# A change to a kernel

A Trainium2 kernel in Tile. Each change is traced through the code before it is run; then its result is given, and at the end why.

## The inputs

From the reference program:

~~~python
D_MODEL = 1024
BATCH = 1
SEQ = 512
DEPTH = 1
D_CONV = D_MODEL // 2
CONV_WIDTH = 31
GROUP_DIM = 64
N_HEADS = 8
N_KV_HEADS = 2
HEAD_DIM = 64
D_ATTN = N_HEADS * HEAD_DIM
D_KV = N_KV_HEADS * HEAD_DIM
WINDOW = 128
BLOCK = 128
D_IN = 2 * D_CONV + D_ATTN + 2 * D_KV
N_GROUPS = 4
EXPERTS_PER_GROUP = 8
N_EXPERTS = N_GROUPS * EXPERTS_PER_GROUP
TOP_K = 2
D_EXPERT = D_MODEL // 4
ALPHA = (2.0 * DEPTH) ** 0.25
BETA = (8.0 * DEPTH) ** -0.25
EPS = 1e-5
NEG_INF = -1e30
kernel_name = "hymba_conformer_swa_sink_hmoe_deepnorm_adaln"
_drawn_inputs = setup_inputs
def setup_inputs(seed: int = 0) -> dict:
    key = jax.random.key(seed)
    ks = jax.random.split(key, 32)
    L, D = DEPTH, D_MODEL
    nrm = lambda k, shp, s: jax.random.normal(k, shp, jnp.float32) * s
    col_scale = jnp.concatenate([
        jnp.full((2 * D_CONV,), BETA), jnp.ones((D_ATTN + D_KV,)), jnp.full((D_KV,), BETA)])
    return {
        "x": nrm(ks[0], (BATCH, SEQ, D), 1.0),
        "c": nrm(ks[1], (BATCH, D), 1.0),
        "w_ada": nrm(ks[2], (L, D, 6 * D), 0.5 * D ** -0.5),
        "b_ada": nrm(ks[3], (L, 6 * D), 0.02),
        "w_in": nrm(ks[4], (L, D, D_IN), D ** -0.5) * col_scale,
        "b_in": nrm(ks[5], (L, D_IN), 0.02),
        "conv_w": nrm(ks[6], (L, CONV_WIDTH, D_CONV), CONV_WIDTH ** -0.5),
        "conv_b": nrm(ks[7], (L, D_CONV), 0.02),
        "conv_ln_g": 1.0 + nrm(ks[8], (L, D_CONV), 0.02),
        "conv_ln_b": nrm(ks[9], (L, D_CONV), 0.02),
        "conv_out_g": 1.0 + nrm(ks[10], (L, D_CONV), 0.02),
        "sinks": nrm(ks[11], (L, N_HEADS), 0.5),
        "attn_out_g": 1.0 + nrm(ks[12], (L, D_ATTN), 0.02),
        "w_out": nrm(ks[13], (L, D_CONV + D_ATTN, D), (D_CONV + D_ATTN) ** -0.5 * BETA),
        "b_out": nrm(ks[14], (L, D), 0.02),
        "ln1_g": 1.0 + nrm(ks[15], (L, D), 0.02),
        "ln1_b": nrm(ks[16], (L, D), 0.02),
        "w_router_group": nrm(ks[17], (L, D, N_GROUPS), D ** -0.5),
        "b_router_group": nrm(ks[18], (L, N_GROUPS), 0.01),
        "w_router_expert": nrm(ks[19], (L, D, N_EXPERTS), D ** -0.5),
        "b_router_expert": nrm(ks[20], (L, N_EXPERTS), 0.01),
        "w_gate": nrm(ks[21], (L, N_EXPERTS, D, D_EXPERT), D ** -0.5 * BETA),
        "w_up": nrm(ks[22], (L, N_EXPERTS, D, D_EXPERT), D ** -0.5 * BETA),
        "w_down": nrm(ks[23], (L, N_EXPERTS, D_EXPERT, D), D_EXPERT ** -0.5 * BETA),
        "ln2_g": 1.0 + nrm(ks[24], (L, D), 0.02),
        "ln2_b": nrm(ks[25], (L, D), 0.02),
    }
def setup_inputs(seed=0):
    import zlib
    import numpy as np
    out = dict(_drawn_inputs(seed))
    spreads = {}
    factors = {'b_ada': 4.806,
     'b_in': 5.545,
     'conv_b': 7.882,
     'conv_ln_g': 8.0,
     'conv_ln_b': 8.0,
     'conv_out_g': 8.0,
     'sinks': 8.0,
     'attn_out_g': 8.0,
     'b_out': 8.0,
     'ln1_g': 2.848,
     'ln1_b': 2.85,
     'w_router_group': 4.556,
     'b_router_group': 8.0,
     'w_router_expert': 4.519,
     'b_router_expert': 8.0,
     'w_gate': 4.15,
     'w_up': 3.991,
     'w_down': 4.012,
     'ln2_g': 2.859,
     'ln2_b': 2.806}
    for name, (base, spread) in spreads.items():
        noise = np.random.default_rng([zlib.crc32(name.encode()), seed]).standard_normal(out[name].shape)
        drawn = base * np.exp(spread * noise) if base else spread * noise
        out[name] = __import__('jax').numpy.asarray(drawn.astype(out[name].dtype))
    for name, factor in factors.items():
        out[name] = (out[name] * factor).astype(out[name].dtype)
    return out
~~~

## The kernel

This version passes the check below. Parts that the changes do not touch are left out, as marked.

~~~python
from contextlib import ExitStack
import concourse.bass as bass
import concourse.tile as tile
from concourse import mybir
from concourse.masks import make_identity
from concourse._compat import with_exitstack
F32 = mybir.dt.float32
F32R = mybir.dt.float32r
BF = mybir.dt.bfloat16
I32 = mybir.dt.int32
U32 = mybir.dt.uint32
AF = mybir.ActivationFunctionType
ALU = mybir.AluOpType
ET = mybir.EngineType
AX = mybir.AxisListType
P = 128
SEQ = 512
D = 1024
NB = 4
KD = 8
NE = 32
FE = 256
DC = 512
TAPS = 31
ALPHA = 2.0 ** 0.25
EPS = 1e-5
BIGN = -1e30
NOSLOT = 4096.0
@with_exitstack
def hymba_block(ctx, tc, x, c, w_ada, b_ada, w_in, b_in, conv_w, conv_b, conv_ln_g, conv_ln_b,
# ... lines 31 to 35 left out
    w_gate, w_up, w_down = w_gate[0], w_up[0], w_down[0]
    dbg = dbg or {}
    def pool(name, bufs=1, **kw):
        return ctx.enter_context(tc.tile_pool(name=name, bufs=bufs, **kw))
    cst = pool("cst")
    ringW = pool("ringW", NRW)
# ... lines 42 to 44 left out
    ps = ps1.enter_context(tc.tile_pool(name="ps", bufs=1, space=bass.MemoryType.PSUM))
    mid = ExitStack()
    pm_ = mid.enter_context(tc.tile_pool(name="mid", bufs=1))
    p1 = ExitStack()
    ph = p1.enter_context(tc.tile_pool(name="ph", bufs=1, side="right"))
    pc1 = p1.enter_context(tc.tile_pool(name="cst1", bufs=1, side="right"))
    inp = ExitStack()
    pi = inp.enter_context(tc.tile_pool(name="inp", bufs=1, side="right"))
    def psA(name):
        return ps.tile([P, 512], F32, tag="A", name=name, bufs=4)
    def psB(name):
        return ps.tile([P, 512], F32, tag="B", name=name, bufs=2)
    def pstp(name):
        return ps.tile([P, 512], F32, tag="tp", name=name, bufs=2)
    def w4(name, dt=F32):
        return pr.tile([P, D], dt, tag="w4", name=name, bufs=4)
    def k2(name, dt=F32):
        return ph.tile([P, 512], dt, tag="k2", name=name, bufs=3)
    def bcast(ap, n):
        return bass.AP(tensor=ap.tensor, offset=ap.offset, ap=[[0, n]] + [list(a) for a in ap.ap])
    V, S, T, G = nc.vector, nc.scalar, nc.tensor, nc.gpsimd
    class Ring:
        def __init__(self, pl, n):
            self.pl, self.n, self.todo, self.out, self.end = pl, n, [], 0, 0
        def push(self, key, load):
            self.todo.append((key, load))
            self.pump()
        def pump(self):
            while self.todo and self.out < self.end + self.n:
                key, load = self.todo.pop(0)
                ck[key] = self.pl.tile([P, 2048], F32, tag="ck", name="ck_" + "_".join(map(str, key)))
                load(ck[key])
                self.out += 1
        def done(self, n=1):
            self.end += n
            self.pump()
    ck = {}
    RW, RS = Ring(ringW, NRW), Ring(ringS, NRS)
# ... lines 83 to 85 left out
    xacc = cst.tile([P, NB, D], F32, name="xacc")
# ... lines 87 to 94 left out
    def later_load(dst, src):
        small_loads.append((dst, src))
    def some(n):
        for _ in range(min(n, len(small_loads))):
            nc.sync.dma_start(*small_loads.pop(0))
    def stage_rows(key, src, n):
        r = nrow[0]
        rows[key] = r
        nrow[0] += n
        later_load(stg[r:r + n, :], src)
# ... lines 105 to 117 left out
    bm = pc1.tile([P, 2, 512], F32, tag="bm", name="bm")
# ... lines 119 to 121 left out
    sinkb = pc1.tile([P, 8], F32, name="sinkb")
    later_load(sinkb, bcast(sinks[0], P))
    brb = pc1.tile([P, 40], F32, name="brb")
# ... lines 125 to 127 left out
    wr = pc1.tile([P, KD, 40], F32, name="wr")
# ... lines 129 to 131 left out
    l1g = cst.tile([P, KD], F32, name="l1g")
    later_load(l1g, ln1_g[0].rearrange("(p k) -> p k", k=KD))
    l1b = cst.tile([P, KD], F32, name="l1b")
    later_load(l1b, ln1_b[0].rearrange("(p k) -> p k", k=KD))
    def load_ada0(a, i):
        def go(t):
            src = w_ada[2 * i * P:2 * (i + 1) * P, 0:2048].rearrange("(kk p) (v h n) -> p kk v h n", kk=2, v=2, h=2)
            tv = t.rearrange("p (kk v n) -> p kk v n", kk=2, v=2)
            for kk in range(2):
                nc.sync.dma_start(tv[:, kk], src[:, kk, :, a, :])
        return go
    def load_in(c0, c1=None):
        def go(t):
            tv = t.rearrange("p (k c) -> p k c", k=KD)
            if c1 is None:
                nc.sync.dma_start(tv, w_in[:, c0:c0 + 256].rearrange("(k p) c -> p k c", p=P))
            else:
                for s, c_ in enumerate((c0, c1)):
                    nc.sync.dma_start(tv[:, :, s * P:(s + 1) * P], w_in[:, c_:c_ + P].rearrange("(k p) c -> p k c", p=P))
        return go
    def load_ada(s, k):
        return lambda t: nc.sync.dma_start(t, w_ada[k * P:(k + 1) * P, s * 2048:(s + 1) * 2048])
    for i in range(4):
        RS.push(("a0", 0, i), load_ada0(0, i))
# ... lines 156 to 171 left out
    ident = cst.tile([P, P], F32, name="ident")
    make_identity(nc, ident)
    identb = pc1.tile([P, P], BF, name="identb")
    G.tensor_copy(identb, ident)
    sel = pc1.tile([P, 2], F32, name="sel")
    V.tensor_add(sel, ident[:, 0:64:32], ident[:, 64:128:32])
    bd = pc1.tile([P, P], F32, name="bd")
# ... lines 179 to 181 left out
    on512 = pc1.tile([P, P], F32, name="on512")
    V.memset(on512, 1.0 / DC)
    onesb = cst.tile([P, P], BF, name="onesb")
    V.memset(onesb, 1.0)
    triu = cst.tile([P, P], BF, name="triu")
    G.affine_select(out=triu, in_=onesb, pattern=[[1, P]], compare_op=ALU.is_gt, fill=0.0,
                    base=0, channel_multiplier=-1)
    maskf = k2("maskf")[:, 0:256]
    V.memset(maskf, 0.0)
    G.affine_select(out=maskf[:, 0:128], in_=maskf[:, 0:128], pattern=[[1, P]],
                    compare_op=ALU.is_gt, fill=BIGN, base=0, channel_multiplier=-1)
    G.affine_select(out=maskf[:, 128:256], in_=maskf[:, 128:256], pattern=[[-1, P]],
                    compare_op=ALU.is_ge, fill=BIGN, base=0, channel_multiplier=1)
    maskb = pc1.tile([P, 256], BF, name="maskb")
    G.tensor_copy(maskb, maskf)
    iota1 = cst.tile([P, 512], F32, name="iota1")
    G.iota(iota1, pattern=[[1, 512]], base=0, channel_multiplier=0, allow_small_or_imprecise_dtypes=True)
    iota0 = cst.tile([P, 32], F32, name="iota0")
    G.iota(iota0, pattern=[[1, 32]], base=0, channel_multiplier=0, allow_small_or_imprecise_dtypes=True)
    epst = cst.tile([P, 1], F32, name="epst")
    V.memset(epst, EPS)
    mhalf = cst.tile([P, 1], F32, name="mhalf")
    V.memset(mhalf, -0.5)
    s4 = cst.tile([P, NB, 2, 4], F32, name="s4")
    V.memset(s4, 1.0)
    for k in range(2):
        G.iota(s4[:, :, k, 0], pattern=[[P, NB]], base=1, channel_multiplier=1, allow_small_or_imprecise_dtypes=True)
    tp = pstp("tp_stc")
    T.transpose(tp[:, 0:24], stc, ident[0:24, 0:24])
    colc = pc1.tile([P, 24], F32, name="colc")
    V.tensor_copy(colc, tp[:, 0:24])
    sil = pc1.tile([P, KD], F32, name="sil")
    S.activation(sil, colc[:, 0:KD], AF.Silu)
    crep = pc1.tile([P, KD, 32], F32, name="crep")
    V.tensor_copy(crep, sil[:, :, None].to_broadcast([P, KD, 32]))
    bsc1 = pc1.tile([P, KD], F32, name="bsc1")
    V.tensor_scalar(bsc1, colc[:, 16:24], 1.0, None, op0=ALU.add)
    col = pc1.tile([P, 64], F32, name="col")
    cw = pc1.tile([P, NB, 32], F32, name="cw")
    def C(key, i=0, n=1):
        r = rows[key] + i
        return col[:, r:r + n]
    def columns():
        tp = pstp("tp_stg")
        T.transpose(tp[:, 0:64], stg, ident[0:64, 0:64])
        V.tensor_copy(col, tp[:, 0:64])
        tp = pstp("tp_cw")
        for g in range(4):
            T.transpose(tp[:, g * 32:g * 32 + TAPS], cws[:, g * P:(g + 1) * P], ident[:TAPS, :TAPS])
        V.tensor_copy(cw[:, :, 0:TAPS], tp[:, :P].rearrange("p (g t) -> p g t", t=32)[:, :, 0:TAPS])
    xT = ph.tile([P, KD, SEQ], F32, tag="b16", name="xT", bufs=1)
    def x_t(k):
        tp = pstp("tp_x")
        for b in range(NB):
            T.transpose(tp[:, b * P:(b + 1) * P], xacc[:, b, k * P:(k + 1) * P], ident)
        (V.tensor_copy if k % 2 else S.copy)(xT[:, k, :], tp)
    def ada0(acc, a, i):
        t = ck["a0", a, i].rearrange("p (kk v n) -> p kk v n", kk=2, v=2)
        for kk in range(2):
            for v in range(2):
                j = 2 * kk + v
                T.matmul(acc[j * 32:(j + 1) * 32, :], crep[:, 2 * i + kk, :], t[:, kk, v, :], start=i == 0,
                         stop=i == 3, tile_position=(0, j * 32))
        RS.done()
    sh1 = pc1.tile([P, KD], F32, name="sh1")
    sc1 = pc1.tile([P, KD], F32, name="sc1")
    def finish0(acc, a):
        ms = k2("ms0")
        V.tensor_copy(ms, acc)
        pc = pstp("pc0")[:, 0:8]
        for q in range(4):
            T.matmul(pc[:, 2 * q:2 * q + 2], ms[:, q * P:(q + 1) * P], sel, start=True, stop=True)
        pv = pc.rearrange("p (q v) -> p v q", v=2)
        ks = slice(4 * a, 4 * a + 4)
        V.tensor_add(sc1[:, ks], pv[:, 1, :], bsc1[:, ks])
        V.tensor_add(sh1[:, ks], pv[:, 0, :], colc[:, 8 + 4 * a:12 + 4 * a])
    hh = pi.tile([P, KD, SEQ], F32R, name="hh")
    hl = pi.tile([P, KD, SEQ], F32R, name="hl")
    def h_hi(k):
        S.activation(hh[:, k, :], xT[:, k, :], AF.Identity, bias=sh1[:, k:k + 1], scale=sc1[:, k:k + 1])
    def h_lo(k):
        V.tensor_scalar(xT[:, k, :], xT[:, k, :], sc1[:, k:k + 1], sh1[:, k:k + 1], op0=ALU.mult, op1=ALU.add)
        V.tensor_sub(hl[:, k, :], xT[:, k, :], hh[:, k, :].bitcast(F32))
    vp = pm_.tile([P, 4, 30 + SEQ], F32, name="vp")
    V.memset(vp[:, :, 0:30], 0.0)
    kT = pm_.tile([P, SEQ], F32, name="kT")
    vt = pm_.tile([P, NB, P], F32, name="vt")
    units = []
    def src_u(g, half):
        return lambda: [ck["u", g].rearrange("p (k c) -> p k c", k=KD)[:, :, half * P:(half + 1) * P]]
    def src_q(j):
        return lambda: [ck["q", s].rearrange("p (k c) -> p k c", k=KD)[:, :, j * 64:(j + 1) * 64] for s in range(2)]
    def src_kv(half):
        return lambda: [ck["kv",].rearrange("p (k c) -> p k c", k=KD)[:, :, half * P:(half + 1) * P]]
    def split(u, a):
        srcs = units[u][1]()
        hi, lo = [pi.tile([P, 512], F32R, tag="w2", name=n, bufs=8).rearrange("p (k c) -> p k c", k=4)
                  for n in ("whi", "wlo")]
        w = P // len(srcs)
        for i, src in enumerate(srcs):
            cs = slice(i * w, (i + 1) * w)
            S.activation(hi[:, :, cs], src[:, 4 * a:4 * a + 4, :], AF.Copy)
            V.tensor_sub(lo[:, :, cs], src[:, 4 * a:4 * a + 4, :], hi[:, :, cs].bitcast(F32))
        return hi, lo
    def mm(acc, w, a):
        hi, lo = w
        for i, (l, r) in enumerate(((hi, hh), (lo, hh), (hi, hl))):
            for k in range(4):
                T.matmul(acc, l[:, k, :], r[:, 4 * a + k, :], start=a == 0 and i == 0 and k == 0,
                         stop=a == 1 and i == 2 and k == 3)
    vtaps, ptaps = [], []
    def conv_groups(gs):
        yps = {}
        def v(g, j):
            if j == 0:
                V.tensor_scalar(y[:, g, :], vp[:, g, 0:SEQ], cw[:, g, 0:1], C("cb", g), op0=ALU.mult, op1=ALU.add)
            else:
                V.scalar_tensor_tensor(y[:, g, :], vp[:, g, j:j + SEQ], cw[:, g, j:j + 1], y[:, g, :],
                                       op0=ALU.mult, op1=ALU.add)
        def p(g, j):
            if j == 1:
                yps[g] = pm_.tile([P, SEQ], F32, tag="yp", name="yp", bufs=2)
                S.activation(yps[g], vp[:, g, j:j + SEQ], AF.Copy, scale=cw[:, g, j:j + 1])
                return
            t = pm_.tile([P, SEQ], F32, tag="yt", name="yt", bufs=2)
            S.activation(t, vp[:, g, j:j + SEQ], AF.Copy, scale=cw[:, g, j:j + 1])
            G.tensor_tensor(yps[g], yps[g], t, op=ALU.add)
        def m(g):
            G.tensor_tensor(y[:, g, :], y[:, g, :], yps[g], op=ALU.add)
        vs = [0] + list(range(NPT + 1, TAPS))
        vtaps.extend(lambda g=g, j=j: v(g, j) for j in vs for g in gs)
        ptaps.extend(lambda g=g, j=j: p(g, j) for j in range(1, NPT + 1) for g in gs)
        ptaps.extend(lambda g=g: m(g) for g in gs)
    def fill(nv, np_):
        for lst, n in ((vtaps, nv), (ptaps, np_)):
            for _ in range(min(n, len(lst))):
                lst.pop(0)()
    held = {}
    def post_ua(g, acc):
        held[g] = acc
    def post_ub(g, acc):
        sg = pm_.tile([P, 512], F32, tag="sg", name="sg", bufs=2)
        S.activation(sg, acc, AF.Sigmoid, bias=C("bu", 4 + g))
        V.scalar_tensor_tensor(vp[:, g, 30:], held[g], C("bu", g), sg, op0=ALU.add, op1=ALU.mult)
        if g % 2:
            conv_groups((g - 1, g))
        RW.done()
    def post_q(j, acc):
        S.activation(qT[:, j, :], acc, AF.Identity, bias=C("bq", j))
        if j == 3:
            RW.done(2)
    def post_k(acc):
        S.activation(kT, acc, AF.Identity, bias=C("bkv", 0))
    def post_v(acc):
        vT = pm_.tile([P, 512], F32, tag="sg", name="vT", bufs=2)
        S.activation(vT, acc, AF.Identity, bias=C("bkv", 1))
        tp = pstp("tp_v")
        for b in range(NB):
            T.transpose(tp[:, b * P:(b + 1) * P], vT[:, b * P:(b + 1) * P], ident)
        V.tensor_copy(vt.rearrange("p b c -> p (b c)"), tp)
        RW.done()
    for g in range(4):
        units.append((f"u{g}a", src_u(g, 0), lambda a, g=g: post_ua(g, a)))
        units.append((f"u{g}b", src_u(g, 1), lambda a, g=g: post_ub(g, a)))
    for j in range(4):
        units.append((f"q{j}", src_q(j), lambda a, j=j: post_q(j, a)))
    units.append(("k", src_kv(0), post_k))
    units.append(("v", src_kv(1), post_v))
    modd = dram.tile([2, 4, 512], F32, name="modd")
# ... lines 351 to 367 left out
    def step(n):
        for _ in range(n):
            next(lat, None)
# ... lines 371 to 400 left out
    y = ph.tile([P, KD, SEQ], F32, tag="b16", name="y", bufs=1)
# ... lines 402 to 421 left out
    pr0 = rws.enter_context(tc.tile_pool(name="rows0", bufs=1, side="right", reuse_waits="tile"))
    row = {nm_: pr0.tile([P, D], F32, name="r" + nm_) for nm_ in ("lg", "g1")}
    nc.sync.dma_start(row["lg"], bcast(ln1_g[0], P))
    att = ExitStack()
    pa_ = att.enter_context(tc.tile_pool(name="att", bufs=1, side="right", reuse_waits="tile"))
    def load_wo(o):
        def go(t):
            tv = t.rearrange("p (k c) -> p k c", k=2)
            if o < 2:
                nc.sync.dma_start(tv, w_out[o * 256:(o + 1) * 256, :].rearrange("(k p) c -> p k c", p=P))
            else:
                wv = w_out[512:1024, :].rearrange("(s j c) n -> s c j n", s=2, j=4)
                for s in range(2):
                    nc.sync.dma_start(tv[s * 64:(s + 1) * 64], wv[s][:, 2 * (o - 2):2 * (o - 1), :])
        return go
# ... lines 437 to 439 left out
    def exp_table():
        i = S.preload_act_table_set("natural_log_exp_and_others")
        tc.keep_in_program_order(i)
    def rstd(pm, nm, rt=None):
        if rt is None:
            rt = pa_.tile([P, 512], F32, tag="t2", name=nm, bufs=4)
        S.activation(rt, pm, AF.Ln, bias=epst)
        S.activation(rt, rt, AF.Exp, scale=-0.5)
        return rt
    sinkj = pc1.tile([P, 8], F32, name="sinkj")
    V.tensor_copy(sinkj.rearrange("p (h s j) -> p h s j", h=2, s=2), sinkb.rearrange("p (s h j) -> p h s j", s=2, h=2))
    st_ = {}
    def scores(b):
        k0 = 0 if b else 1
        keys = slice((b - 1 + k0) * P, (b + 1) * P)
        mb = maskb[:, None, k0 * P:].to_broadcast([P, 2, 256 - k0 * P])
# ... lines 456 to 467 left out
    def soft(b):
        k0 = 0 if b else 1
        sp = st_[b]
        ex = pa_.tile([P, 4, 2, 256], F32, tag="ex", name="ex", bufs=2)
        nm = pa_.tile([P, 8], F32, tag="nm", name="nm", bufs=2)
        es = pa_.tile([P, 8], F32, tag="es", name="es", bufs=2)
        rs = pa_.tile([P, 8], F32, tag="rs", name="rs", bufs=2)
        for h in range(2):
# ... lines 476 to 481 left out
            for i in (2 * h, 2 * h + 1):
                for j in range(2):
                    q = 2 * i + j
                    S.activation(ex[:, i, j, k0 * P:], sp[i][:, j, k0 * P:], AF.Exp, bias=nm[:, q:q + 1],
                                 scale=0.125, accum_out=rs[:, q:q + 1])
            S.activation(es[:, hs], es[:, hs], AF.Exp)
        for h in range(2):
# ... lines 489 to 496 left out
    def values(b):
        k0 = 0 if b else 1
        ex = st_[b]
        pts = {}
        for kt in range(k0, 2):
            for s in range(2):
# ... lines 503 to 505 left out
                pT = pa_.tile([P, 512], F32, tag="pT", name="pT", bufs=4)
                (V.tensor_copy if s else S.copy)(pT, tp)
                pts[kt, s] = pT
        po = psB("po")
# ... lines 510 to 513 left out
        sq = pa_.tile([P, 512], F32, tag="t2", name="sqa", bufs=4) if b < NB - 1 else k2("sqa")
        S.activation(sq, po, AF.Square)
        st_[b] = po, sq
    def att_rms(b, rt=None):
        po, sq = st_[b]
        pm = pstp("pm")
        T.matmul(pm, bd, sq, start=True, stop=True)
        rt = rstd(pm, "rta", rt)
        for j in range(4):
            js = slice(j * P, (j + 1) * P)
            V.scalar_tensor_tensor(yA[:, j, b * P:(b + 1) * P], po[:, js], C("ag", j), rt[:, js],
                                   op0=ALU.mult, op1=ALU.mult)
    def conv_mean():
        pm = pstp("lnm")
        for g in range(4):
            T.matmul(pm, on512, y[:, g, :], start=g == 0, stop=g == 3)
        for g in range(4):
            V.tensor_sub(y[:, g, :], y[:, g, :], pm)
            S.activation(vp[:, g, 0:512], y[:, g, :], AF.Square)
    def conv_norm():
        pv = pstp("lnv")
        for g in range(4):
            T.matmul(pv, on512, vp[:, g, 0:512], start=g == 0, stop=g == 3)
        rc = rstd(pv, "rc")
        for g in range(4):
            V.tensor_mul(y[:, g, :], y[:, g, :], rc)
    def conv_silu():
        for g in range(4):
            tc.keep_in_program_order(S.activation(y[:, g, :], y[:, g, :], AF.Silu, bias=C("cbb", g), scale=C("cg", g)))
        exp_table()
        for g in range(4):
            S.activation(vp[:, g, 0:512], y[:, g, :], AF.Square)
    def conv_rms():
        pms = []
        for g in range(4):
            pms.append(psA("rm"))
            T.matmul(pms[g], bd, vp[:, g, 0:512], start=True, stop=True)
        for g in range(4):
            rt = rstd(pms[g], "rtr")
            V.scalar_tensor_tensor(y[:, g, :], y[:, g, :], C("cog", g), rt, op0=ALU.mult, op1=ALU.mult)
    exp_table()
    scores(0)
    step(1)
    soft(0)
    step(1)
    scores(1)
    fill(6, 4)
    step(1)
    values(0)
    step(1)
    soft(1)
    fill(99, 99)
    step(1)
    scores(2)
    step(1)
    values(1)
    step(1)
    att_rms(0)
    step(1)
    conv_mean()
    step(1)
    soft(2)
    step(1)
    conv_norm()
    scores(3)
    values(2)
    att_rms(1)
    conv_silu()
    soft(3)
    conv_rms()
    values(3)
    att_rms(2)
    step(99)
    row["bo"] = pc1.tile([P, D], F32, tag="bm", name="rbo")
    nc.sync.dma_start(row["bo"], bcast(b_out[0], P))
    nc.sync.dma_start(row["g1"], bcast(flat[0, 0:1024], P))
    sh2 = cst.tile([P, KD], F32, name="sh2")
    sc2 = cst.tile([P, KD], F32, name="sc2")
    nc.sync.dma_start(sh2, flat[0, 1024:2048].rearrange("(p k) -> p k", k=KD))
    nc.sync.dma_start(sc2, flat[1, 0:1024].rearrange("(p k) -> p k", k=KD))
    wo = [ck["wo", i // 2][:, (i % 2) * D:(i % 2 + 1) * D] for i in range(KD)]
    if "yc" in dbg:
        nc.sync.dma_start(dbg["yc"], y)
    mid.close()
    att.close()
    ringB = pool("ringB", NRB, reuse_waits="tile")
    pr = rws.enter_context(tc.tile_pool(name="rows", bufs=1, side="right", reuse_waits="tile"))
    ctx.enter_context(tc.manual_schedule())
    V.tensor_mul(row["bo"], row["bo"], row["g1"])
    S.activation(row["lg"], row["lg"], AF.Copy, scale=ALPHA)
    seq = [ringW] * NRW + [ringS] * (NRS - 4) + [ringB] * NRB + [ringS] * 4
    NR = len(seq)
    nck = [0]
    W = {}
    def echunk(name, dt=F32):
        t = seq[nck[0] % NR].tile([P, 2048], dt, tag="ck", name=name)
        nck[0] += 1
        return t
    def load_gu(e, a):
        t = echunk(f"gu{e}_{a}").rearrange("p (m k f) -> p m k f", m=2, k=4)
        for m, w in enumerate((w_gate, w_up)):
            nc.sync.dma_start(t[:, m], w[e].rearrange("(p k) f -> p k f", k=KD)[:, 4 * a:4 * a + 4, :])
        W[e, a] = t
    def load_dn(e):
        t = echunk(f"dn{e}").rearrange("p (k n) -> p k n", k=2)
        nc.sync.dma_start(t, w_down[e].rearrange("(k p) n -> p k n", p=P))
        W[e, 2] = t
    loads = []
    for q in range(8):
        es = [8 * j + q for j in range(4)]
        for e in es:
            loads += [lambda e=e, a=a: load_gu(e, a) for a in range(2)] + [lambda e=e: load_dn(e)]
    def emit_loads(upto):
        while loads and nck[0] < upto:
            loads.pop(0)()
    emit_loads(NR - 4)
    xhd = dram.tile([SEQ, D], F32, name="xhd")
    Gc = cst.tile([P, KD], F32, name="Gc")
    Bc = cst.tile([P, KD], F32, name="Bc")
    Aall = cst.tile([P, NB, 32], BF, name="Aall")
    def router_columns():
        V.tensor_scalar(sc2, sc2, 1.0, None, op0=ALU.add)
        V.tensor_mul(Gc, l1g, sc2)
        V.tensor_mul(Bc, l1b, sc2)
        V.tensor_add(Bc, Bc, sh2)
        Bb = w4("Bb").rearrange("p (k t) -> p k t", k=KD)
        V.tensor_copy(Bb, Bc[:, :, None].to_broadcast([P, KD, P]))
        return Bb
    def router_weights(Bb):
        pl = pstp("tp_rb")
        for k in range(KD):
            T.matmul(pl[:, 0:40], Bb[:, k, :], wr[:, k, :], start=k == 0, stop=k == KD - 1)
        V.tensor_add(brb, brb, pl[:, 0:40])
        V.tensor_mul(wr, wr, Gc[:, :, None].to_broadcast([P, KD, 40]))
    def small(nm, n, dt=F32):
        return pr.tile([P, n], dt, tag=f"s_{nm}{n}", name=nm, bufs=2 if nm in ("mv", "ve", "rst", "nmr", "st") else 1)
    sx = {}
    def oproj(b, hf, mids={}):
        t = xacc[:, b, :]
        if hf == 0:
            sx[b, "st"] = small("st", 12)
        st = sx[b, "st"]
        fs = slice(hf * 512, (hf + 1) * 512)
        V.scalar_tensor_tensor(t[:, fs], t[:, fs], ALPHA, row["bo"][:, fs], op0=ALU.mult, op1=ALU.add)
        po = psA("po")
        for i, k in enumerate([4, 5, 6, 7, 0, 1, 2, 3]):
# ... lines 660 to 662 left out
        tm = k2("tm")
        V.tensor_mul(tm, po, row["g1"][:, fs])
        V.tensor_add(t[:, fs], t[:, fs], tm)
        V.bn_stats(st[:, hf * 6:(hf + 1) * 6], t[:, fs])
    def norm1(b):
# ... lines 668 to 673 left out
        G.tensor_tensor(rst, ve, mhalf, op=ALU.pow)
# ... lines 675 to 678 left out
        tv = t.rearrange("t (p k) -> t p k", k=KD)
        h = P if b < NB - 1 else P // 2
        S.activation(xhv[:, 0:h], tv[:, 0:h], AF.Identity, bias=nmr, scale=rst)
        if h < P:
            V.tensor_scalar(xhv[:, h:], tv[:, h:], rst, nmr, op0=ALU.mult, op1=ALU.add)
        nc.sync.dma_start(xhd[b * P:(b + 1) * P, :], xh)
        sx[b, "xh"] = xh
    def residual1(b):
        tv = xacc[:, b, :].rearrange("t (p k) -> t p k", k=KD)
        G.tensor_tensor(tv, sx[b, "xh"].rearrange("t (k p) -> t p k", p=P),
                        row["lg"].rearrange("t (p k) -> t p k", k=KD), op=ALU.mult)
    def transposed(b):
        xh = sx[b, "xh"]
        xhT = w4("xhT").rearrange("p (k t) -> p k t", k=KD)
        for hf in range(2):
            tp = pstp("tp_h")
            for q in range(4):
                T.transpose(tp[:, q * P:(q + 1) * P], xh[:, (4 * hf + q) * P:(4 * hf + q + 1) * P], ident)
            (V.tensor_copy if hf and b == NB - 1 else S.copy)(
                xhT[:, 4 * hf:4 * hf + 4, :].rearrange("p k t -> p (k t)"), tp)
        sx[b, "xhT"] = xhT
    def logits(b):
        for k in range(KD):
            T.matmul(pls[:, b, :], sx[b, "xhT"][:, k, :], wr[:, k, :], start=k == 0, stop=k == KD - 1)
    rt_ = {}
    def choose(bs):
        pl = pls[:, bs[0]:bs[-1] + 1, :]
        n = len(bs)
        b0 = bs[0]
        lg = small("lg", 40 * n).rearrange("p (b c) -> p b c", b=n)
        V.tensor_add(lg, pl, brb[:, None, :].to_broadcast([P, n, 40]))
        g8 = small("g8", 8 * n).rearrange("p (b c) -> p b c", b=n)
        gi = small("gi", 8 * n, U32).rearrange("p (b c) -> p b c", b=n)
        for i in range(n):
            V.max(out=g8[:, i, :], in_=lg[:, i, 0:8])
        for i in range(n):
            V.max_index(gi[:, i, :], g8[:, i, :], lg[:, i, 0:8])
        gf = small("gf", n)
        V.tensor_copy(gf, gi[:, :, 0])
# ... lines 718 to 721 left out
        for i in range(n):
            V.scalar_tensor_tensor(em[:, i, :].rearrange("p (g e) -> p g e", g=4),
                                   om[:, i, :, None].to_broadcast([P, 4, 8]), BIGN,
                                   lg[:, i, 8:40].rearrange("p (g e) -> p g e", g=4), op0=ALU.mult, op1=ALU.add)
        e8 = small("e8", 8 * n).rearrange("p (b c) -> p b c", b=n)
        ei = small("ei", 8 * n, U32).rearrange("p (b c) -> p b c", b=n)
# ... lines 728 to 733 left out
        E = Eall[:, 2 * b0:2 * (b0 + n), :]
# ... lines 735 to 738 left out
        dd = small("dd", 6 * n).rearrange("p (b c) -> p b c", b=n)
        V.tensor_sub(dd[:, :, 0:4], lg[:, :, 0:4], g8[:, :, 0:1].to_broadcast([P, n, 4]))
        V.tensor_sub(dd[:, :, 4:6], e8[:, :, 0:2], e8[:, :, 0:1].to_broadcast([P, n, 2]))
        S.activation(dd, dd, AF.Exp)
        rt_[b0] = dd
    def rank(bs):
        for b in bs:
            T.matmul(prk[:, b, :], triu, Aall[:, b, :], start=True, stop=b == 0, skip_group_check=True)
            for bb in range(b):
                T.matmul(prk[:, b, :], onesb, Aall[:, bb, :], start=False, stop=bb == b - 1, skip_group_check=True)
    def first_slots(bs):
        n = len(bs)
        b0 = bs[0]
        E = Eall[:, 2 * b0:2 * (b0 + n), :]
# ... lines 753 to 757 left out
        R = R32[:, 2 * b0:2 * (b0 + n), :]
# ... lines 759 to 763 left out
    def slots0(bs):
        for b in bs:
            for k in range(2):
                c = 2 * b + k
                for j in range(4):
                    T.matmul(psl[j * 32:(j + 1) * 32, 0:8], R32[:, c, :], Ltok[:, c, 8 * j:8 * j + 8],
                             start=c == 0, stop=c == 7, tile_position=(0, j * 32), skip_group_check=True)
# ... lines 771 to 784 left out
    def tables(b):
        L = pr.tile([P, 2, 4, 32], F32R, tag="L", name="L", bufs=2)
# ... lines 787 to 791 left out
        def products():
            for k in range(2):
                c = 2 * b + k
                for j in range(4):
                    T.matmul(psl[j * 32:(j + 1) * 32, 8:24], R32[:, c, :], L[:, k, 1:3, 8 * j:8 * j + 8].bitcast(F32),
                             start=False, stop=c == 7, tile_position=(0, j * 32), skip_group_check=True)
                T.matmul(ptab, L[:, k].rearrange("p a e -> p (a e)"), Rs[k], start=c == 0, stop=c == 7,
                         skip_group_check=True)
        return products
    Eall = pr.tile([P, 2 * NB, 32], F32, name="Eall")
    R32 = pr.tile([P, 2 * NB, 32], F32, name="R32")
    Ltok = pr.tile([P, 2 * NB, 32], F32, name="Ltok")
    rkall = pr.tile([P, 2 * NB], F32, name="rkall")
# ... lines 805 to 812 left out
    psl = psA("psl")[:, 0:32]
    oproj(0, 1)
    router_weights(Bb)
    norm1(0)
    for b in range(1, NB):
        oproj(b, 0)
        transposed(b - 1)
        residual1(b - 1)
        if b < NB - 1:
            oproj(b, 1, {2: lambda: logits(b - 1)})
        else:
            done = []
            early = [0, 1, 2]
            oproj(b, 1, {1: lambda: (logits(2), choose(early)), 6: lambda: rank(early),
                         7: lambda: (first_slots(early), gates(early), done.append(tables(0)))})
            slots0(early)
            done[0]()
        norm1(b)
    emit_loads(NR - 3)
    done = tables(1)
    transposed(3)
    logits(3)
    done()
    choose([3])
    residual1(3)
    rank([3])
    first_slots([3])
    slots0([3])
    NS = 8 + 4 * 32
    tk = cst.tile([P, NS], F32, name="tk")
    gt = cst.tile([P, NS], F32, name="gt")
    tk2 = cst.tile([P, 32], F32, name="tk2")
    gt2 = cst.tile([P, 32], F32, name="gt2")
    ixa = cst.tile([P, NS], F32, name="ixa")
    idx = cst.tile([P, NS], I32, name="idx")
    def index(c0, c1):
        V.tensor_scalar(ixa[:, c0:c1], tk[:, c0:c1], 0.0, NOSLOT, op0=ALU.is_equal, op1=ALU.mult)
        V.scalar_tensor_tensor(idx[:, c0:c1], tk[:, c0:c1], -1.0, ixa[:, c0:c1], op0=ALU.add, op1=ALU.add)
    V.tensor_copy(tk[:, 0:8], psl[:, 0:8])
    index(0, 8)
    done = tables(2)
    done()
    gates([3])
    done = tables(3)
    done()
    rws.close()
    p1.close()
    mg = pool("mg", side="right", reuse_waits="tile")
    mo = pool("mo", side="right", reuse_waits="tile")
    xgb, xgx = [], []
    for i in range(NX + 2):
        t = (mg if i < 4 else mo).tile([P, D], F32, name=f"xg{i}")
        (xgx if i else xgb).append(t)
    G.memset(xgb[0], 0.0)
    def gather(slot, t, r=P):
        G.indirect_dma_start(out=t[0:r], out_offset=None, in_=xhd,
                             in_offset=bass.IndirectOffsetOnAxis(ap=idx[0:r, slot:slot + 1], axis=0),
                             bounds_check=SEQ - 1, oob_is_err=False)
    gather(0, xgb[0])
    for t in xgx:
        G.memset(t, 0.0)
    for b in range(NB):
        T.matmul(pcn, onesb, Aall[:, b, :], start=b == 0, stop=b == NB - 1, skip_group_check=True)
    cnt = cst.tile([P, 32], I32, name="cnt")
    V.tensor_copy(cnt, pcn)
    tmp = mo.tile([P, 4, 512], F32, name="gs")
    tab = tmp[:, 0:2, :].rearrange("p a n -> p (a n)")[:, 0:544]
    V.memset(tab[:, 512:544], 0.0)
    V.tensor_copy(tab[:, 0:512], ptab)
    bsl = tmp[:, 2, 0:16]
    V.tensor_copy(bsl, psl[:, 8:24])
    V.tensor_add(gt[:, 0:8], bsl[:, 0:8], bsl[:, 8:16])
    tb2 = tmp[:, 1, 128:256]
    V.tensor_copy(tb2.rearrange("p (r c) -> p r c", r=2), tab[:, None, 32:96].to_broadcast([P, 2, 64]))
    ps2 = pstp("tp_s2")[:, 0:P]
    T.transpose(ps2, tb2, ident)
    x2 = tmp[:, 1, 256:352]
    V.tensor_copy(x2, ps2[:, 0:96])
    V.tensor_copy(tk2, x2[:, 0:32])
    V.tensor_add(gt2, x2[:, 32:64], x2[:, 64:96])
    psx = pstp("tp_sx")
    for j in range(4):
        T.transpose(psx[:, j * P:(j + 1) * P], tab[:, 32 + j * P:32 + (j + 1) * P], ident)
    V.tensor_copy(tmp[:, 3, :], psx)
    xsl = tmp[:, 3, :].rearrange("p (j a e) -> p j a e", j=4, a=4)
    V.tensor_copy(tk[:, 8:NS].rearrange("p (j e) -> p j e", j=4), xsl[:, :, 0, :])
    index(8, NS)
    V.tensor_add(gt[:, 8:NS].rearrange("p (j e) -> p j e", j=4), xsl[:, :, 1, :], xsl[:, :, 2, :])
    if "xhd" in dbg:
        nc.sync.dma_start(dbg["xhd"], xhd)
        nc.sync.dma_start(dbg["x1d"].rearrange("(b p) n -> p b n", p=P), xacc)
        nc.sync.dma_start(dbg["tk"], tk)
        nc.sync.dma_start(dbg["gt"], gt)
        nc.sync.dma_start(dbg["cnt"], cnt)
    ps1.close()
    pe = pool("pe", space=bass.MemoryType.PSUM, reuse_waits="tile")
    def psR(name):
        return pe.tile([P, 512], F32, tag="r", name=name, bufs=7)
    g2r = mo.tile([P, D], F32, name="g2r")
    nc.sync.dma_start(g2r, bcast(flat[1, 1024:2048], P))
    l1br = tmp[:, 2:4, :].rearrange("p a n -> p (a n)")
    nc.sync.dma_start(l1br, bcast(ln1_b[0], P))
    emit_loads(NR)
    sel2 = mo.tile([P, 64], F32, name="sel2")
    V.tensor_add(sel2, ident[:, 0:64], ident[:, 64:128])
    def to_xt(xg, nm="x", n=P):
        xt = mo.tile([P, KD, P], F32, name="xt" + nm)[:, :, 0:n]
        for hf in range(2):
            tp = psR("tp_g")
            for q in range(4):
                T.transpose(tp[:, q * n:(q + 1) * n], xg[0:n, (4 * hf + q) * P:(4 * hf + q + 1) * P], ident[0:n, 0:n])
            for q in range(4):
                k = 4 * hf + q
                if q < XTA:
                    S.activation(xt[:, k, :], tp[:, q * n:(q + 1) * n], AF.Identity, bias=Bc[:, k:k + 1],
                                 scale=Gc[:, k:k + 1])
                else:
                    V.tensor_scalar(xt[:, k, :], tp[:, q * n:(q + 1) * n], Gc[:, k:k + 1], Bc[:, k:k + 1],
                                    op0=ALU.mult, op1=ALU.add)
        return xt
    def one_hot(tcol):
        oh = mo.tile([P, SEQ], F32R, tag="oh", name="oh", bufs=NOH)
        V.tensor_scalar(oh, iota1, 1.0, tcol, op0=ALU.add, op1=ALU.is_equal)
        return oh
    def fold(e, eng=G):
        eng.tensor_tensor(W[e, 2], W[e, 2], g2r[:, None, :].to_broadcast([P, 2, D]), op=ALU.mult)
    def scaled(pys, gate, g2=False):
        ys = []
        for n in range(2):
            yh = mo.tile([P, 512], F32R, tag="yh", name="yh", bufs=2)
            yl = mo.tile([P, 512], F32R, tag="yl", name="yl", bufs=2)
            if g2:
# ... lines 945 to 947 left out
                V.tensor_sub(yl, t, yh.bitcast(F32))
            else:
                S.activation(yh, pys[n], AF.Copy, scale=gate)
                V.scalar_tensor_tensor(yl, pys[n], gate, yh.bitcast(F32), op0=ALU.mult, op1=ALU.subtract)
            ys.append((yh, yl))
        return ys
    def add(pc, b, n):
        fs = slice(n * 512, (n + 1) * 512)
        V.tensor_add(xacc[:, b, fs], xacc[:, b, fs], pc)
    def combine(oh, ys):
        for n in range(2):
            pcs = [psR("pc") for b in range(NB)]
            for i in range(2):
                for b, pc in enumerate(pcs):
                    T.matmul(pc, oh[:, b * P:(b + 1) * P], ys[n][i], start=i == 0, stop=i == 1)
            for b, pc in enumerate(pcs):
                add(pc, b, n)
    def extra(slot, e, xt):
        at = mo.tile([P, 2, P], F32, tag="at", name="at", bufs=1)
        oh = one_hot(tk[:, slot:slot + 1])
        def a_t(a, k):
            tp = psR("tp_a")
            T.transpose(tp[:, 0:P], a, ident)
            V.tensor_copy(at[:, k, :], tp[:, 0:P])
        gus = [psR("gu0"), psR("gu1")]
        for h in range(2):
            for k in range(KD):
                T.matmul(gus[h][:, 0:FE], xt[:, k, :], W[e, k // 4][:, :, k % 4, h * P:(h + 1) * P],
                         start=k == 0, stop=k == KD - 1)
                if h and k == 4:
                    a_t(a, 0)
            a = mo.tile([P, P], F32, tag="a", name="a", bufs=2)
# ... lines 980 to 982 left out
        for k in range(2):
            if k:
                a_t(a, 1)
            for n in range(2):
                T.matmul(pys[n], at[:, k, :], W[e, 2][:, k, n * 512:(n + 1) * 512], start=k == 0, stop=k == 1)
        combine(oh, scaled(pys, gt[:, slot:slot + 1], e % 8 in (0, 7)))
    def extra64(e, xt):
        at = mo.tile([P, 2, P], F32, tag="at", name="at", bufs=1)
        oh = one_hot(tk2[:, e:e + 1])
        def part(h):
            gp = psR("gp2")
            for k in range(4):
                for i in range(2):
                    T.matmul(gp[i * 64:(i + 1) * 64, 0:FE], xt[:, 2 * k + i, :],
                             W[e, k // 2][:, :, (2 * k + i) % 4, h * P:(h + 1) * P],
                             start=k == 0, stop=k == 3, tile_position=(0, i * 64))
            gs = mo.tile([P, FE], F32, tag="gs2", name="gs2", bufs=2)
            S.copy(gs, gp[:, 0:FE])
            return gs
        def act(h, gs):
            ag = psR("ag")
            for i in range(2):
                T.matmul(ag[:, i * 64:(i + 1) * 64], gs[:, i * P:(i + 1) * P], sel2, start=True, stop=True)
            a = mo.tile([P, P], F32, tag="a", name="a", bufs=2)[:, 0:64]
            S.activation(a, ag[:, 0:64], AF.Silu)
            V.tensor_mul(at[:, h, 0:64], a, ag[:, 64:128])
        gs0 = part(0)
        gs1 = part(1)
        act(0, gs0)
        act(1, gs1)
        pys = [psR("py0"), psR("py1")]
        for n in range(2):
            for k in range(2):
                T.matmul(pys[n][k * 64:(k + 1) * 64, :], at[:, k, 0:64], W[e, 2][:, k, n * 512:(n + 1) * 512],
                         start=True, stop=True, tile_position=(0, k * 64))
        combine(oh, scaled(pys, gt2[:, e:e + 1], e % 8 in (0, 7)))
    ENG = [ET.PE, ET.Activation, ET.DVE, ET.Pool]
    ns = {}
    def count(e, engines):
        return nc.values_load(cnt[0:1, e:e + 1], min_val=0, max_val=SEQ, engines=engines,
                              skip_runtime_bounds_check_because="counts of 512 tokens")
    def counts(q):
        if q < 8:
            ns[q] = [count(8 * j + q, ENG) for j in range(4)]
    def fetch(q, j):
        e = 8 * j + q
        n = count(e, [ET.Pool])
        with tc.If(n > 32):
            with tc.If(n > 96) as big:
                gather(8 + e, xgx[j])
            with big.Else():
                gather(8 + e, xgx[j], 64)
    def more(q, j, n):
        e = 8 * j + q
        bufs = [xgx[j], xgx[NX]]
        def block(b):
            if b < 3:
                with tc.If(n > 32 + P * (b + 1)):
                    gather(8 + 32 * (b + 1) + e, bufs[(b + 1) % 2])
            extra(8 + 32 * b + e, e, to_xt(bufs[b % 2]))
            if b < 3:
                with tc.If(n > 32 + P * (b + 1)):
                    block(b + 1)
        with tc.If(n > 32):
            with tc.If(n > 96) as big:
                block(0)
            with big.Else():
                extra64(e, to_xt(bufs[0], n=64))
    def base(q, xt):
        es = [8 * j + q for j in range(4)]
        last = q == 7
        gu = pe.tile([P, 512], F32, name="gub")
        def gate_up(ks, js):
            for k in ks:
                for j in js:
                    T.matmul(gu[j * 32:(j + 1) * 32, :], xt[:, k, j * 32:(j + 1) * 32], W[es[j], k // 4][:, :, k % 4, :],
                             start=k == 0, stop=k == KD - 1, tile_position=(0, j * 32))
        def down(py, n, js):
            for k in range(2):
                for j in js:
                    T.matmul(py[j * 32:(j + 1) * 32, :], at[:, k, j * 32:(j + 1) * 32],
                             W[es[j], 2][:, k, n * 512:(n + 1) * 512], start=k == 0, stop=k == 1,
                             tile_position=(0, j * 32))
        if last:
            gate_up(range(KD), range(3))
            more(q, 3, ns[q][3])
            for b in range(NB):
                V.scalar_tensor_tensor(xacc[:, b, :], l1br, ALPHA, xacc[:, b, :], op0=ALU.mult, op1=ALU.add)
            gate_up(range(KD), [3])
            oh = one_hot(tk[:, q:q + 1])
        else:
            oh = one_hot(tk[:, q:q + 1])
            gate_up(range(4), range(4))
            counts(q + 1)
            gate_up(range(4, KD), range(4))
        a = mo.tile([P, FE], F32, name="ab")
        S.activation(a, gu[:, 0:FE], AF.Silu)
        V.tensor_mul(a, a, gu[:, FE:2 * FE])
        if last:
            nxt = [[residual(b, n) for n in range(2)] for b in range(2)]
        else:
            nxt = to_xt(xgb[0], "b")
        at = mo.tile([P, 2, P], F32, name="atb")
        tp = psR("tp_a")
        for k in range(2):
            T.transpose(tp[:, k * P:(k + 1) * P], a[:, k * P:(k + 1) * P], ident)
        V.tensor_copy(at.rearrange("p k t -> p (k t)"), tp[:, 0:2 * P])
        pys = [psR("py") for n in range(2)]
        for js in [[0, 1, 2], [3]] if last else [[0, 1, 2, 3]]:
            for n in range(2):
                down(pys[n], n, js)
        return nxt, oh, scaled(pys, gt[:, q:q + 1], q in (0, 7))
    def residual(b, n):
        pc = psR("pc")
        T.matmul(pc, ident, xacc[:, b, n * 512:(n + 1) * 512], start=True, stop=False, skip_group_check=True)
        return pc
    counts(0)
    for j in range(4):
        fetch(0, j)
    xt = to_xt(xgb[0], "b")
    for q in range(8):
        if q < 7:
            gather(q + 1, xgb[0])
        if q == 0:
            xt, oh, ys = base(q, xt)
            combine(oh, ys)
        for j in range(4):
            if 0 < q < 7:
                fold(8 * j + q)
            if q < 7 or j < 3:
                more(q, j, ns[q][j])
            if q < 7:
                fetch(q + 1, j)
        if q:
            xt, oh, ys = base(q, xt)
            if q < 7:
                combine(oh, ys)
        emit_loads(12 * (q + 1) + NR)
    rows2 = echunk("rw").rearrange("p (a n) -> p a n", a=2)
    for i, src in enumerate((ln2_g[0], ln2_b[0])):
        nc.sync.dma_start(rows2[:, i, :], bcast(src, P))
    def f_small(nm, n):
        return mo.tile([P, n], F32, tag=nm, name=nm, bufs=2)
    def f_add(b):
        G.tensor_tensor(xacc[:, b, :], xacc[:, b, :], rows2[:, 1, :], op=ALU.add)
        nc.sync.dma_start(out[b * P:(b + 1) * P, :], xacc[:, b, :])
    pcs = xt
    for b in range(NB):
        if b >= len(pcs):
            pcs.append([residual(b, n) for n in range(2)])
        st = f_small("stf", 12)
        for n in range(2):
            pc = pcs[b][n]
            for i in range(2):
                T.matmul(pc, oh[:, b * P:(b + 1) * P], ys[n][i], start=False, stop=i == 1, skip_group_check=True)
            V.bn_stats(st[:, n * 6:(n + 1) * 6], pc)
        mv = f_small("mvf", 2)
        V.bn_aggr(mv, st)
        ve = f_small("vef", 1)
        V.tensor_scalar(ve, mv[:, 1:2], EPS, None, op0=ALU.add)
        rst = f_small("rstf", 1)
        G.tensor_tensor(rst, ve, mhalf, op=ALU.pow)
        if b:
            f_add(b - 1)
        t = xacc[:, b, :]
        for n in range(2):
            fs = slice(n * 512, (n + 1) * 512)
            V.scalar_tensor_tensor(t[:, fs], pcs[b][n], mv[:, 0:1], rows2[:, 0, fs], op0=ALU.subtract, op1=ALU.mult)
        if b < NB - 1:
            S.activation(t, t, AF.Copy, scale=rst)
        else:
            V.scalar_tensor_tensor(t[:, 0:512], t[:, 0:512], rst, rows2[:, 1, 0:512], op0=ALU.mult, op1=ALU.add)
            S.activation(t[:, 512:D], t[:, 512:D], AF.Copy, scale=rst)
            G.tensor_tensor(t[:, 512:D], t[:, 512:D], rows2[:, 1, 512:D], op=ALU.add)
            for n in range(2):
                fs = slice(n * 512, (n + 1) * 512)
                nc.sync.dma_start(out[b * P:(b + 1) * P, fs], t[:, fs])
TCK = dict(schedule_with_timeline_sim=True)
NPT = 12
NVF = 5
NPF = 3
NRW = 3
NRS = 5
NRB = 7
NX = 4
NOH = 2
XTA = 4
_INS = ['x', 'c', 'w_ada', 'b_ada', 'w_in', 'b_in', 'conv_w', 'conv_b', 'conv_ln_g', 'conv_ln_b',
        'conv_out_g', 'sinks', 'attn_out_g', 'w_out', 'b_out', 'ln1_g', 'ln1_b', 'w_router_group',
        'b_router_group', 'w_router_expert', 'b_router_expert', 'w_gate', 'w_up', 'w_down', 'ln2_g', 'ln2_b']
_OUTS = [((1, 512, 1024), 'float32')]
def kernel(**inputs):
# ... lines 1175 to 1179 left out
    for name in _INS:
        a = _np.ascontiguousarray(inputs[name])
        arrays[f"in_{name}_dram"] = a
        args.append(nc.dram_tensor(f"in_{name}_dram", a.shape, mybir.dt.from_np(a.dtype), kind="ExternalInput").ap())
    for i, (shape, dtype) in enumerate(_OUTS):
        dt = mybir.dt.from_np(_np.dtype(dtype))
        args.append(nc.dram_tensor(f"out_{i}_dram", shape, dt, kind="ExternalOutput").ap())
# ... lines 1187 to 1191 left out
~~~

## The check

Each version is built for the chip and then run in the instruction-level simulator with its race detector on. The run must end, and the outputs must be finite and agree with the reference within bounds. A version can fail by a data race, a semaphore race, a deadlock, NaN or inf, wrong values, a read of memory that it has not written, or a refusal by the build. The simulator fills memory that was never written with NaN and refuses most reads of bytes that still belong to an earlier tile. Tile gives a tile its slot at its first write; tiles of one tag take their slots in the order in which the code first writes them, while other ready work may be reordered; a deadlock over slots is found when the kernel is built.

## Change 1, to the kernel above

~~~diff
--- before.py
+++ after.py
@@ -599,8 +599,8 @@
     ringB = pool("ringB", NRB, reuse_waits="tile")
     pr = rws.enter_context(tc.tile_pool(name="rows", bufs=1, side="right", reuse_waits="tile"))
     ctx.enter_context(tc.manual_schedule())
-    V.tensor_mul(row["bo"], row["bo"], row["g1"])
-    S.activation(row["lg"], row["lg"], AF.Copy, scale=ALPHA)
+    tc.keep_in_program_order(V.tensor_mul(row["bo"], row["bo"], row["g1"]))
+    tc.keep_in_program_order(S.activation(row["lg"], row["lg"], AF.Copy, scale=ALPHA))
     seq = [ringW] * NRW + [ringS] * (NRS - 4) + [ringB] * NRB + [ringS] * 4
     NR = len(seq)
     nck = [0]
@@ -863,13 +863,14 @@
     for i in range(NX + 2):
         t = (mg if i < 4 else mo).tile([P, D], F32, name=f"xg{i}")
         (xgx if i else xgb).append(t)
-    G.memset(xgb[0], 0.0)
+    for t in xgb + xgx[:3]:
+        G.memset(t, 0.0)
     def gather(slot, t, r=P):
         G.indirect_dma_start(out=t[0:r], out_offset=None, in_=xhd,
                              in_offset=bass.IndirectOffsetOnAxis(ap=idx[0:r, slot:slot + 1], axis=0),
                              bounds_check=SEQ - 1, oob_is_err=False)
     gather(0, xgb[0])
-    for t in xgx:
+    for t in xgx[3:]:
         G.memset(t, 0.0)
     for b in range(NB):
         T.matmul(pcn, onesb, Aall[:, b, :], start=b == 0, stop=b == NB - 1, skip_group_check=True)
@@ -1048,6 +1049,14 @@
                 block(0)
             with big.Else():
                 extra64(e, to_xt(bufs[0], n=64))
+    def extras(q):
+        for j in range(4):
+            if 0 < q < 7:
+                fold(8 * j + q)
+            if q < 7 or j < 3:
+                more(q, j, ns[q][j])
+            if q < 7:
+                fetch(q + 1, j)
     def base(q, xt):
         es = [8 * j + q for j in range(4)]
         last = q == 7
@@ -1063,7 +1072,9 @@
                     T.matmul(py[j * 32:(j + 1) * 32, :], at[:, k, j * 32:(j + 1) * 32],
                              W[es[j], 2][:, k, n * 512:(n + 1) * 512], start=k == 0, stop=k == 1,
                              tile_position=(0, j * 32))
-        if last:
+        if q == 0:
+            gate_up(range(KD), range(4))
+        elif last:
             gate_up(range(KD), range(3))
             more(q, 3, ns[q][3])
             for b in range(NB):
@@ -1078,6 +1089,10 @@
         a = mo.tile([P, FE], F32, name="ab")
         S.activation(a, gu[:, 0:FE], AF.Silu)
         V.tensor_mul(a, a, gu[:, FE:2 * FE])
+        if q == 0:
+            extras(0)
+            oh = one_hot(tk[:, q:q + 1])
+            counts(q + 1)
         if last:
             nxt = [[residual(b, n) for n in range(2)] for b in range(2)]
         else:
@@ -1103,20 +1118,11 @@
     for q in range(8):
         if q < 7:
             gather(q + 1, xgb[0])
-        if q == 0:
-            xt, oh, ys = base(q, xt)
+        if q:
+            extras(q)
+        xt, oh, ys = base(q, xt)
+        if q < 7:
             combine(oh, ys)
-        for j in range(4):
-            if 0 < q < 7:
-                fold(8 * j + q)
-            if q < 7 or j < 3:
-                more(q, j, ns[q][j])
-            if q < 7:
-                fetch(q + 1, j)
-        if q:
-            xt, oh, ys = base(q, xt)
-            if q < 7:
-                combine(oh, ys)
         emit_loads(12 * (q + 1) + NR)
     rows2 = echunk("rw").rearrange("p (a n) -> p a n", a=2)
     for i, src in enumerate((ln2_g[0], ln2_b[0])):
~~~

### Trace

1. The hunks, in order.
 - Hunk 1 wraps the two instructions right after `tc.manual_schedule()` in `tc.keep_in_program_order`. It touches `row["bo"]`, `row["g1"]` and `row["lg"]`.
 - Hunk 2 moves the memsets of `xgx[:3]` ahead of `gather(0, xgb[0])`; those of `xgx[3:]` stay after it. It touches the pools `mg` and `mo`.
 - Hunk 3 adds `extras(q)`, holding the old loop body of `fold`, `more` and `fetch`.
 - Hunk 4 gives `base(0)` its own branch: all of `gate_up` in one go, with no `one_hot` and no `counts` there.
 - Hunk 5 puts `extras(0)`, then `one_hot`, then `counts(1)`, after `V.tensor_mul(a, a, gu[:, FE:2 * FE])` when q is 0.
 - Hunk 6 has the outer loop call `extras(q)` for q>0, then `base`, then `combine` for q<7.

2. Hunk 1. Does the wrapper receive an instruction, and can it close a cycle? `conv_silu` already wraps `S.activation(...)` the same way, so the Scalar call returns something the method accepts. The Vector call is the same kind of builder call. Both lines come first after manual scheduling begins. Their inputs are the DMAs into `row["bo"]`, `row["g1"]` and `row["lg"]`, all issued earlier in the text. Keeping an instruction behind earlier text cannot make any earlier instruction wait on it. Values and operands are unchanged. How the method behaves inside a manual schedule is not printed, and nothing printed makes it fail.

3. Hunk 2, the indices. `NX + 2` is 6, so i runs 0 to 5. `xgb` is [xg0] and `xgx` is [xg1..xg5]. `(mg if i < 4 else mo)` places xg0..xg3 in `mg` and xg4, xg5 in `mo`. Thus `xgb + xgx[:3]` is exactly the four `mg` tiles, and `xgx[3:]` is xg4 and xg5. Every tile is still cleared exactly once.

4. Is each tile cleared before a gather that may skip rows? The first gathers into `xgx` are `fetch(0, j)` for j=0..3, far below both memset loops. `xgx[4]` is filled first inside `more`, later still. `gather(0, xgb[0])` follows the clearing of xg0 in both versions. Rows dropped by `bounds_check` therefore hold zeros or older finite rows, never unwritten bytes. The loop variable `t` is not captured by any printed function here.

5. Could Pool now wait for ever at the earlier memsets? The `mg` tiles reuse space on the right side, after `rws.close()` and `p1.close()`. The printed accessors of those closed pools, down to `done = tables(3)` and its call, all stand earlier in the text. The release wait thus points only backward, and the other engines also run in text order. Later text uses `ident`, `onesb`, `Aall`, `Bc` and `Gc`, all from `cst`, not from the closed pools. No cycle forms; gather 0 merely starts later.

6. Names in hunks 3 to 6. `extras` uses `fold`, `more`, `fetch` and `ns`, all defined above it. Since `counts(0)` runs before the loop, `ns[0]` exists when `base(0)` calls `extras(0)`. At q=0, `counts(1)` runs after `extras(0)`, so `ns[1]` exists for `extras(1)`. Inside `extras(0)`, `fetch(1, j)` loads its own count with `n = count(e, [ET.Pool])`, so it does not need `ns[1]`. Fewer count registers are live than before, because the old `base(0)` took `counts(1)` ahead of the extras.

7. Loop by hand. At q=0: gather 1 into xg0, `gate_up` on `xt`, Silu and product into `a`, four `more(0, j)` and `fetch(1, j)`, one-hot, counts(1), `to_xt(xgb[0], "b")`, transposes, `down`, `scaled`, then `combine`. At q=3: gather 4, `extras(3)` with folds, `base(3)` in the else branch with counts(4), `combine`. At q=7: `extras(7)` with j=0..2 and neither fold nor fetch; `base(7)` takes `elif last` and calls `more(7, 3)`; no combine. Middle and last trips match the old sequence.

8. Does the tile `a` ("ab"), live across `extras(0)`, share a slot with the `a` of `extra`? The inner ones say `tag="a", bufs=2`; the outer says only `name="ab"`. Were the variable name its tag, "ab" would share a tag with the repeated inner allocations, while its transposes come later in the text. The six `xg` tiles settle it: all are made through the variable `t` with no tag, in pools of one buffer, and must be live together. So an explicit name supplies the tag, and "ab" has a slot apart. `atb` is allocated only after the extras, also apart from "at".

9. PSUM. "gub" is one bank and tag "r" has 7, for 8 in all. Before `extras(0)`, `base(0)` holds only "gub", whose Silu and product readers both precede the extras. It holds no "r" slot. The extras thus have seven banks, as they do for q≥1. `combine` takes four, after the printed readers of `pys` in `scaled`, whose g2 lines are left out. The base's own `tp_a`, `py` and `pc` tiles come after the extras. The PE writes to "gub" complete before its readers through Tile's dependencies, and the next "gub" waits for them.

10. Slots of "oh", "yh" and "yl", two each. With `oh` moved below `extras(0)`, no one-hot is held while the extras cycle through both slots. Had it stayed above, its reader in `combine` would come after several reallocations. The lines `extras(0)` then `oh = one_hot(tk[:, q:q + 1])` close this. `scaled` runs after the extras, so the base's `yh` and `yl` are not held across them either.

11. `xt`. The q=0 value in tag "xtb" is read by all of `gate_up` before `nxt = to_xt(xgb[0], "b")` takes that slot again. The extras use "xtx", so nothing overwrites it. Gather 1 into xg0 waits for the transposes of the pre-loop `to_xt`, and `nxt` reads slot 1, the right one for q=1.

12. Weights. `down` in `base(0)` reads `W[es[j], 2]` after the extras, but `emit_loads(12 * (q + 1) + NR)` still stands at the end of the trip, so none of chunks 0 to 11 is replaced early. `fold` is skipped at q=0, and `scaled(..., q in (0, 7))` with `e % 8 in (0, 7)` applies g2 there, so no factor is doubled or lost.

13. `xgx` at q=0: `more(0, j)` reads `xgx[j]`, then `fetch(1, j)` refills it, the same order as before. The additions into `xacc` now take extras before base; every term is still added once, so only float32 rounding moves. `tk`, `tk2`, `gt` and `gt2` are written before the loop.

14. `a` crosses `tc.If` blocks: written by Vector before them, read by TensorE after. In `base(7)` the passing text already carries "gub" across `more(7, 3)`, and Tile inserts the waits. Each engine passes its own pre-branch work first, so neither side can miss it.

15. Weighing. No fault is established. The riskiest new access is the transpose of `a` after four conditional extras; its own tag "ab" and the retained ordering close it. The small remaining doubt is the builder's handling of `keep_in_program_order` under the manual schedule. The forecast is that the version passes.

Verdict before the run: it passes the check (chance of passing: 90 in 100).

### Result

The version passed the check.

## Why change 1 passed

A near version deadlocked:

~~~text
DeadlockException: Deadlock detected!
Tile gu9_0_4600 (needed by I-4601, InstDMACopy from kernel.py::615) is waiting for a slot of tag 'ck' of pool 'ringW' (bufs=3); all of that tag's slots are held by dn0_1648, gu0_0_1642, gu0_1_1645.
Tile oh_2414 (needed by I-2388, BassTileConditionalBlock from kernel.py::1047) is waiting for a slot of tag 'oh' (without tag= or offset=, a tile's tag is its name) of pool 'mo' (bufs=2); only 1 of that tag's slots is held (by oh_2327), but this control-flow block can't start until as many are free as its body uses.
If the tiles on a line above must be live at the same time, raise bufs= for their tag or give some of them another tag.
[cut]
~~~

From that version to this one:

~~~diff
--- before.py
+++ after.py
@@ -1050,5 +1050,13 @@
             with big.Else():
                 extra64(e, to_xt(bufs[0], n=64))
-    def base(q, xt, extras):
+    def extras(q):
+        for j in range(4):
+            if 0 < q < 7:
+                fold(8 * j + q)
+            if q < 7 or j < 3:
+                more(q, j, ns[q][j])
+            if q < 7:
+                fetch(q + 1, j)
+    def base(q, xt):
         es = [8 * j + q for j in range(4)]
         last = q == 7
@@ -1066,7 +1074,5 @@
                              tile_position=(0, j * 32))
         if q == 0:
-            oh = one_hot(tk[:, q:q + 1])
             gate_up(range(KD), range(4))
-            counts(q + 1)
         elif last:
             gate_up(range(KD), range(3))
@@ -1084,5 +1090,8 @@
         S.activation(a, gu[:, 0:FE], AF.Silu)
         V.tensor_mul(a, a, gu[:, FE:2 * FE])
-        extras()
+        if q == 0:
+            extras(0)
+            oh = one_hot(tk[:, q:q + 1])
+            counts(q + 1)
         if last:
             nxt = [[residual(b, n) for n in range(2)] for b in range(2)]
@@ -1107,12 +1116,4 @@
         fetch(0, j)
     xt = to_xt(xgb[0], "b")
-    def extras(q):
-        for j in range(4):
-            if 0 < q < 7:
-                fold(8 * j + q)
-            if q < 7 or j < 3:
-                more(q, j, ns[q][j])
-            if q < 7:
-                fetch(q + 1, j)
     for q in range(8):
         if q < 7:
@@ -1120,5 +1121,5 @@
         if q:
             extras(q)
-        xt, oh, ys = base(q, xt, lambda: extras(0) if q == 0 else None)
+        xt, oh, ys = base(q, xt)
         if q < 7:
             combine(oh, ys)
~~~

The riskiest change is running `extras(0)` inside `base(0)`, because a tile taken before it and read after it stays live across conditional blocks. The "oh" tag has `bufs=NOH`, two slots, and `extra` and `extra64` each take one through `one_hot`; nested `block` calls take more. In `base(0)` the line `oh = one_hot(tk[:, q:q + 1])` now follows `extras(0)`, and the reader of `oh` is `combine` after `base`, so no base one-hot is held while the blocks start.

The near version put that line first in `if q == 0:`, before `gate_up` and `extras()`. The message gives the rule for `oh`: this control-flow block cannot start until as many slots are free as its body uses. One slot was held by `oh_2327`, which is the base's one-hot, since that is the first call of `one_hot` to run; so the block I-2388 could not start. `combine` lies behind that block, so the slot never came free.

The `gu9_0` line follows from this: `gu9_0` is chunk 15, NR is 3+1+7+4 = 15, so it reuses a `ringW` slot of expert 0. Its `gu0_0`, `gu0_1` and `dn0` are read in the blocks of `more(0, 0)`, and `dn0` also by `down` after them, so none of the three slots came free.

For q≥1 the extras come before the one-hot, and at q=7 `more(q, 3, ns[q][3])` does too.

On a chip. No chip run of this version is shown, and a pass in the simulator leaves that open.

The trace in hindsight. The forecast was right. Step 10 decided it: it named the two "oh" slots and the line order that keeps them free. It gave the danger as later reallocations; the message gives the stricter rule, that the block asks at its start for every `oh` slot its body uses. Step 8's tag rule is confirmed by the message's words "a tile's tag is its name". Step 2's doubt about `keep_in_program_order` under the manual schedule was a guess on unseen builder code; the pass settles it for this build. Steps 9, 10 and 12 rested partly on `scaled`, whose g2 lines are left out; the pass bears them out in the simulator only.

To carry over. To be counted when conditional blocks are moved between a tile's first write and its last read: the slots of every tag whose tiles the block bodies first write. By the message on `oh`, a block starts only when as many are free as the tiles that its body first writes use, so another tile of the same tag held across it can deadlock the build.
